# A change to a kernel

A Trainium2 kernel in Tile. Each change is traced through the code before it is run; then its result is given, and at the end why.

## The inputs

From the reference program:

~~~python
D_MODEL = 1024
BATCH = 1
SEQ = 512
DEPTH = 1
HEAD_DIM = 64
N_FOX_HEADS = 8
N_SB_HEADS = 8
FOX_WIDTH = N_FOX_HEADS * HEAD_DIM
SB_WIDTH = N_SB_HEADS * HEAD_DIM
IN_COLS = 3 * FOX_WIDTH + N_FOX_HEADS + 3 * SB_WIDTH + 2 * D_MODEL
D_FF = 2816
CONV_WIDTH = 3
Q_BLOCK = 128
LN_EPS = 1e-5
N_MOD = 6
DEEPNORM_ALPHA = (2.0 * DEPTH) ** 0.25
DEEPNORM_BETA = (8.0 * DEPTH) ** -0.25
ATTN_SCALE = HEAD_DIM ** -0.5
kernel_name = "fox_stickbreak_gated_hybrid_deepnorm_adaln"
_drawn_inputs = setup_inputs
def setup_inputs(seed: int = 0) -> dict:
    key = jax.random.key(seed)
    ks = jax.random.split(key, 17)
    f32 = jnp.float32
    d = D_MODEL
    nrm = lambda k, shape, s: jax.random.normal(k, shape, f32) * s
    return {
        "x": nrm(ks[0], (BATCH, SEQ, d), 1.0),
        "c": nrm(ks[1], (BATCH, d), 1.0),
        "w_ada": nrm(ks[2], (d, N_MOD * d), 0.1 * d ** -0.5),
        "b_ada": nrm(ks[3], (N_MOD * d,), 0.01),
        "w_in": nrm(ks[4], (d, IN_COLS), d ** -0.5),
        "b_forget": jnp.linspace(1.0, 5.0, N_FOX_HEADS, dtype=f32) + nrm(ks[5], (N_FOX_HEADS,), 0.1),
        "w_fox_proj": nrm(ks[6], (FOX_WIDTH, d), FOX_WIDTH ** -0.5),
        "w_sb_proj": nrm(ks[7], (SB_WIDTH, d), SB_WIDTH ** -0.5),
        "w_o": nrm(ks[8], (d, d), DEEPNORM_BETA * d ** -0.5),
        "ln1_g": 1.0 + nrm(ks[9], (d,), 0.02),
        "ln1_b": nrm(ks[10], (d,), 0.02),
        "w_up": nrm(ks[11], (d, 2 * D_FF), d ** -0.5),
        "conv_w": nrm(ks[12], (CONV_WIDTH, 2 * D_FF), CONV_WIDTH ** -0.5),
        "conv_b": nrm(ks[13], (2 * D_FF,), 0.01),
        "w_down": nrm(ks[14], (D_FF, d), DEEPNORM_BETA * D_FF ** -0.5),
        "ln2_g": 1.0 + nrm(ks[15], (d,), 0.02),
        "ln2_b": nrm(ks[16], (d,), 0.02),
    }
def setup_inputs(seed=0):
    import zlib
    import numpy as np
    out = dict(_drawn_inputs(seed))
    spreads = {}
    factors = {'b_ada': 6.635,
     'ln1_g': 2.728,
     'ln1_b': 2.798,
     'conv_b': 8.0,
     'ln2_g': 2.859,
     'ln2_b': 2.858}
    for name, (base, spread) in spreads.items():
        noise = np.random.default_rng([zlib.crc32(name.encode()), seed]).standard_normal(out[name].shape)
        drawn = base * np.exp(spread * noise) if base else spread * noise
        out[name] = __import__('jax').numpy.asarray(drawn.astype(out[name].dtype))
    for name, factor in factors.items():
        out[name] = (out[name] * factor).astype(out[name].dtype)
    return out
~~~

## The kernel

This version passes the check below. Parts that the changes do not touch are left out, as marked.

~~~python
from contextlib import ExitStack
import concourse.bass as bass
import concourse.tile as tile
from concourse import mybir
from concourse.masks import make_identity
from concourse._compat import with_exitstack
F32 = mybir.dt.float32
F32R = mybir.dt.float32r
BF16 = mybir.dt.bfloat16
AF = mybir.ActivationFunctionType
ALU = mybir.AluOpType
AX = mybir.AxisListType
PSUM = bass.MemoryType.PSUM
P = 128
T = 512
D = 1024
KT = D // P
NB = T // P
DFF = 2816
FT = DFF // P
FP = FT // 2
H = T // 2
NH = 8
ALPHA = 2.0 ** 0.25
EPS = 1e-5
NEG = -1.0e30
W1C = 904
NG = 5
PAIRS = [(1, p) for p in range(4)] + [(0, p) for p in range(4)]
TILES = [(c, p) for p in range(1, 8) for c in "qk"]
TILES += [("sb", j) for j in range(NG, KT)] + [("fox", j) for j in range(KT)]
NZ = 58
LOADS = 5
WBUFS = 3
AHEAD = 2
NSPLIT = 3
LATE = 8
ROWS = (3, 4)
EARLY = 2
GS = 7
SS = 10
GTILES = (3, 5, 7, 8, 12, 16, 20, 24)
WARM = 5, 3, 1
CUT = 5
FILL = (15, 18, 18), (11, 11, 11)
@with_exitstack
def layer_kernel(ctx: ExitStack, tc: tile.TileContext, out, xT, x, c8, wa0, wa1, bcol, w1, wct, wv, bf,
                 wp, wo, lncol, lnrow, wup, cwb, wdp):
    nc = tc.nc
    ctx.enter_context(tc.manual_schedule(engines={nc.sync.engine}))
    V, S, G, PE = nc.vector, nc.scalar, nc.gpsimd, nc.tensor
    cons = ctx.enter_context(tc.tile_pool(name="cons", bufs=1))
    t13 = [tc.dram_tile([P, 1024], F32, name=f"t13_{p}") for p in range(FP)]
    wgt = [tc.dram_tile([P, 512], F32, name=f"wgt_{q}") for q in range(FP)]
    t24 = tc.dram_tile([P, 1024], F32, name="t24")
    grow = [tc.dram_tile([1, D], F32, name=f"grow{i}") for i in range(2)]
    st1 = ExitStack()
    stg = ctx.enter_context(tc.tile_pool(name="stg", bufs=1))
    pp = ctx.enter_context(tc.tile_pool(name="pp", bufs=8, space=PSUM))
    zp = ctx.enter_context(tc.tile_pool(name="zp", bufs=1))
    pre = st1.enter_context(tc.tile_pool(name="pre", bufs=1))
    st0 = ExitStack()
    early = st0.enter_context(tc.tile_pool(name="early", bufs=1))
    cnt, state = [0], {"load": 0, "proc": 0}
    def nm(s):
        cnt[0] += 1
        return f"{s}_{cnt[0]}"
    def bank():
        return pp.tile([P, 512], F32, name=nm("ps"), tag="ps")
    def paced(start, after):
        d = mybir.DependencyInfo(mybir.DependencyClass.Sync, mybir.DependencyReason.DATA)
        tc.add_manual_dep(start.ins, after.ins.name, d, reason="paced")
    def const(shape, dt, s):
        return cons.tile(shape, dt, name=s, tag=s)
    def fl(ap):
        return ap.bitcast(F32)
    def hi_of(o, i, scale=1.0):
        S.activation(o, i, AF.Copy, scale=scale)
    def lo_of(o, i, hi):
        state["read"] = V.tensor_tensor(o, i, fl(hi), ALU.subtract)
        return state["read"]
    def preset(shape, dt, s):
        return pre.tile(shape, dt, name=s, tag=s)
    cbc = preset([P, D], F32, "cbc")
    crow = early.tile([P, P], F32, name="crow", tag="crow")
    c8s = early.tile([KT, P], F32, name="c8s", tag="c8s")
# ... lines 87 to 89 left out
    warm = early.tile([P, 512], BF16, name="warm", tag="warm")
# ... lines 91 to 93 left out
    sel = early.tile([P, KT], BF16, name="sel", tag="sel")
# ... lines 95 to 100 left out
    s3 = early.tile([P, KT], F32, name="s3", tag="s3")
    V.tensor_tensor(s3, ident[:, 0:KT], ident[:, 32:40], ALU.add)
    s = V.tensor_tensor(sel, s3, ident[:, 64:72], ALU.add)
    def top_half(ap):
        return ap.bitcast(BF16).rearrange("p (c t) -> p c t", t=2)[:, :, 1]
# ... lines 106 to 117 left out
    G.affine_select(tri, tri, pattern=[[-1, P]], compare_op=ALU.is_ge, fill=NEG, base=0, channel_multiplier=1)
# ... lines 119 to 128 left out
    def z(dt, s, shape=(P, 512)):
        return zp.tile(list(shape), dt, name=nm(s), tag="z", bufs=NZ)
    def mm3(ps, wh, wl, ah, al, first, last):
        PE.matmul(ps, wh, ah, start=first, stop=False)
        PE.matmul(ps, wh, al, start=False, stop=False)
        return PE.matmul(ps, wl, ah, start=False, stop=last)
    reads, held, pins, convs = [], [], {}, []
    items, depth = [], [LOADS - 1]
    def add_item(src, proc, cols=1024):
        items.append([src, proc, cols, None, None])
        return len(items) - 1
    def weights(i, ahead=AHEAD):
        while state["load"] < min(len(items), i + depth[0]):
            it = items[state["load"]]
            if it[2] == 512:
                late = state.get("late")
                it[3] = late.tile([P, 512], F32, name=nm("rl"), tag="rl", bufs=4) if late else z(F32, "rs")
            else:
                it[3] = stg.tile([P, 1024], F32, name=nm("raw"), tag="raw", bufs=LOADS)
            c = 0
            for src in it[0] if isinstance(it[0], list) else [it[0]]:
                w = src.shape[-1]
                d = nc.sync.dma_start(it[3][:, c : c + w], src)
                c += w
                if depth[0] < LOADS and state["load"] >= depth[0]:
                    if reads[state["load"] - depth[0]] is None:
                        release()
                    paced(d, reads[state["load"] - depth[0]])
            if len(it) > 5:
                G.dma_start(it[3], it[5], accum_op=ALU.add)
            state["load"] += 1
            while state["proc"] <= state["load"] - depth[0]:
                process()
        while state["proc"] < min(len(items), i + 1 + ahead):
            process()
        return items[i][4]
    def release():
        while held:
            k = held.pop(0)
            with tc.issue_after(state["read"].ins):
                items[k][1](items[k][3])
            reads[k] = state["read"]
    def process():
        it = items[state["proc"]]
        if state["proc"] in pins:
            state["lopin"] = pins[state["proc"]]()
        if getattr(it[1], "late", False):
            held.append(state["proc"])
            state["proc"] += 1
            reads.append(None)
            return
        if state["proc"] < EARLY:
            with tc.issue_after(state["k" if state["proc"] else "after"].ins):
                it[4] = it[1](it[3])
        else:
            it[4] = it[1](it[3])
        state["proc"] += 1
        reads.append(state["read"])
        release()
    def split_proc(r, cols=1024):
        h = stg.tile([P, 1024], F32R, name=nm("wh"), tag="wh", bufs=WBUFS)
        l = stg.tile([P, 1024], F32R, name=nm("wl"), tag="wl", bufs=WBUFS)
        state["hi"] = S.activation(h[:, 0:cols], r[:, 0:cols], AF.Copy)
        lo_of(l[:, 0:cols], r[:, 0:cols], h[:, 0:cols])
        return h, l
# ... lines 194 to 196 left out
    fpad = early.tile([P, KT, P], F32R, name="fpad", tag="fpad")
    with tc.issue_after(g.ins):
        G.memset(fl(fpad), 0.0)
    def heat(n):
        return [PE.matmul(grp[5], warm[:, 0:P], warm, start=True, stop=True) for _ in range(n)]
# ... lines 202 to 205 left out
    with tc.issue_after(m.ins):
        heat(WARM[1])
    def mod_sum(w, col, wt, c, e, by=None):
        o = modr[:, w, col, e : e + 1]
        state["read"] = V.scalar_tensor_tensor(wt[:, c], wt[:, c], 1.0, cbc[:, c] if by is None else by, ALU.mult, ALU.mult, accum_out=o)
        return state["read"]
    def mod_col(w, col, wt):
        mod_sum(w, col, wt, slice(0, D), 0)
        b, o = bcols[:, w, col : col + 1], modc[:, w, col : col + 1]
        return V.tensor_tensor(o, modr[:, w, col, 0:1], b, ALU.add)
    x0 = early.tile([P, 512], F32, name="x0", tag="x0")
    def first_load(j):
        wa = [early.tile([P, D], F32, name=nm("wa"), tag="wa", bufs=5) for _ in range(2)]
        r = stg.tile([P, 1024], F32, name=nm("raw"), tag="raw", bufs=LOADS)
# ... lines 220 to 257 left out
    def first_split(j):
        r = pend[j][2]
        h = stg.tile([P, 1024], F32R, name=nm("wh"), tag="wh", bufs=WBUFS)
        l = stg.tile([P, 1024], F32R, name=nm("wl"), tag="wl", bufs=WBUFS)
        if j:
            hi_of(h[:, 0:W1C], r[:, 0:W1C])
        else:
            state["h"] = S.activation(h[:, 0:384], r[:, 0:384], AF.Copy)
        pend[j][2:] = [h, l, r]
    def first_pad(j):
        h, l, r = pend[j][2:]
        if j == 0:
            c = slice(384, W1C)
            lo_of(l[:, c], r[:, c], h[:, c])
        f = slice(W1C - NH, W1C)
        hi_of(fpad[:, j, 0:NH], r[:, f])
        state["after"] = lo_of(fpad[:, j, 64 : 64 + NH], r[:, f], h[:, f])
# ... lines 275 to 307 left out
    def first_ops(j, g):
        h, l = pend[j][2:4]
        a, b = uh[j], ul[j]
        if g == 7:
            return [(fpad[:, j, :], a), (fpad[:, j, :], b)]
        c = slice(g * P, (g + 1) * P)
        return [(h[:, c], a), (l[:, c], a), (h[:, c], b)]
    def first_mm(j, gs):
        ops = [(g, n, m) for g in gs for n, m in enumerate(first_ops(j, g))]
        if j < KT - 1:
            rank = (0, 2, 4, 1, 3, 5)
            ops.sort(key=(lambda o: rank[o[1]] + 3 * (o[0] > 2) if o[0] < 5 else o[1] + 3 * (o[0] == 7)) if j == 0 else lambda o: o[1] + 3 * (o[0] == 7))
        for g, n, (w, u) in ops:
            PE.matmul(grp[g], w, u, start=j == 0 and n == 0, stop=j == KT - 1 and n == (1 if g == 7 else 2))
# ... lines 322 to 344 left out
    att = st2.enter_context(tc.tile_pool(name="att", bufs=1, reuse_waits="tile"))
    OFS = ((0, 0), (2, 0), (0, 128), (1, 0))
    SEG = (((0, 128), (128, 512)), ((0, 512),), ((0, 256),))
    ptc = [[att.tile([P, 384], F32R, name=f"ptc{i}{e}", tag=f"ptc{i}{e}") for e in range(2)] for i in range(2)]
    s2t = [att.tile([P, 512], F32R, name=f"s2_{i}", tag=f"s2_{i}") for i in range(4)]
    m2t = [att.tile([P, 512], F32R, name=f"m2_{i}", tag=f"m2_{i}") for i in range(4)]
# ... lines 351 to 354 left out
    chi = att.tile([NH, 2, 512], F32R, name="chi", tag="chi")
    fq = [z(F32, "fq", (NH, 512)) for i in range(2)]
    def forget_evac():
        S.activation(fq[0], grp[7][64 : 64 + NH, :], AF.Copy)
        V.scalar_tensor_tensor(fq[1], grp[7][0:NH, :], bfs, fq[0], ALU.add, ALU.add)
    def forget(after):
        with tc.issue_after(after.ins):
            S.activation(fq[0], fq[1], AF.Abs)
# ... lines 363 to 373 left out
    def decay_rows(h):
        n = slot_free(idx(0, h))
        if h < 4:
            G.memset(fl(m2t[n][64:68, :]), 1.0)
        G.dma_start(s2t[n][66:68, :], chi[h : h + 1, :, :])
        G.dma_start(m2t[n][64:66, :], chi[h : h + 1, :, :])
# ... lines 380 to 382 left out
    def slot_free(n):
        assert n < 4 or n - 4 in scored
        return n % 4
    def idx(br, h):
        return h if br == 1 else NH + h
# ... lines 388 to 419 left out
    def v_evac(br, j, half, ps):
        vv = z(F32R, "vv")
        v3 = vv.rearrange("s (p q d) -> s p q d", q=4, d=64)
        p3 = ps[:, half * 256 : (half + 1) * 256].rearrange("s (p q d) -> s p q d", q=2, d=64)
        hi_of(v3[:, :, 0::3, :], p3)
        lo_of(v3[:, :, 1:3, :], p3, v3[:, :, 0::3, :])
        vt[(br, j, half)] = vv
    def v_part(br, h, j):
        o = ((h // 2) % 2) * 256 + (h % 2) * P
        return vt[(br, j, h // 4)][:, o : o + P]
    vbk, vfi = {}, []
    def v_proc(r):
        h, l = split_proc(r)
        items[vfi[0]].append(state["hi"])
        return h, l
    def vgroup(br, q, n):
        if q == 0:
            vbk[br] = [bank() for _ in range(NB)]
        ps = vbk[br]
# ... lines 439 to 442 left out
        for k, j in kj:
# ... lines 444 to 446 left out
            PE.matmul(ps[j], uh[k][:, tb], l[:, c], start=False, stop=False)
            PE.matmul(ps[j], ul[k][:, tb], h[:, c], start=False, stop=k == KT - 1)
            if k == KT - 1:
                for half in range(2):
                    v_evac(br, j, half, ps[j])
            yield 3
    def proj(n, after):
        ps = bank()
        h, l = weights(n)
        for k in range(KT):
            c = slice(k * P, (k + 1) * P)
            mm3(ps, h[:, c], l[:, c], uh[k], ul[k], k == 0, k == KT - 1)
            yield 3
        after(ps)
    def stage_a(br, h):
        d = hd[(br, h)]
        bk = [bank(), bank(), bank()]
        def scores(i):
            b, o = OFS[i]
            w = (i + 1) * P
            tb = slice(i * P, (i + 1) * P)
            PE.matmul(bk[b][:, o : o + w], d["s1"][:, tb], d["m1"][:, 0:w], start=True, stop=False)
            PE.matmul(bk[b][:, o : o + w], d["s2"][:, tb], d["m2"][:, 0:w], start=False, stop=True)
        for i in (0, 2, 1, 3):
            scores(i)
        pt = [z(F32, "pt"), z(F32, "pt"), z(F32, "pt")]
        if br == 0:
            sm = att.tile([P, 12], F32, name=nm("sm"), tag="sm", bufs=3)
            for i in (0, 2, 1, 3):
                b, o = OFS[i]
                c = slice(o, o + (i + 1) * P)
                n, m = pt[b][:, c], mska[:, (3 - i) * P : 512]
                V.tensor_tensor_reduce(n, bk[b][:, c], m, -1.0, -NEG, ALU.add, ALU.min, sm[:, i : i + 1])
                S.activation(n, n, AF.Exp, scale=-1.0, bias=sm[:, i : i + 1], accum_out=sm[:, 4 + i : 5 + i])
            V.reciprocal(sm[:, 8:12], sm[:, 4:8])
            for i in (0, 2, 1, 3):
                b, o = OFS[i]
                c = slice(o, o + (i + 1) * P)
                V.tensor_scalar_mul(pt[b][:, c], pt[b][:, c], sm[:, 8 + i : 9 + i])
        else:
            for b in (0, 2, 1):
                w = SEG[b][-1][1]
                om = z(F32, "om")
                S.activation(om[:, 0:w], bk[b][:, 0:w], AF.Sigmoid, scale=-1.0)
                d["last"] = S.activation(pt[b][:, 0:w], bk[b][:, 0:w], AF.Sigmoid)
                G.memset(pt[b][:, SEG[b][0][1] - 1 : w : 384], 0.0)
                for s, e in SEG[b]:
                    d0 = om[:, s + 1 : e][:, ::-1]
                    V.tensor_tensor_scan(d0, d0, dg[:, 513 - (e - s) : 512][:, ::-1], 0.0, ALU.mult, ALU.max)
                    G.tensor_tensor(pt[b][:, s : e - 1], pt[b][:, s : e - 1], om[:, s + 1 : e], ALU.mult)
        d["pt"] = pt
        scored.add(idx(br, h))
        if br == 0 and h + 4 < NH:
            decay_rows(h + 4)
        if br == 1 and h >= 4 and gated:
            decay_rows(h - 4)
    TRL = (((0, 0), (0, 1), (0, 2), (0, 3)), ((1, 1), (1, 2), (1, 3)), ((3, 3), (2, 2), (2, 3)))
# ... lines 504 to 522 left out
    AVL = ((0, 0, 0, 0, 512), (1, 1, 0, 128, 384), (2, 2, 128, 256, 256), (3, 2, 0, 384, 128))
# ... lines 524 to 526 left out
        ps = bank()
        for a, src in enumerate((d["ph"], d["pl"])):
# ... lines 529 to 541 left out
    gt = [None, None]
    def ada_proc(n):
        def f(r):
            with tc.issue_after(state["turn" if n >= 24 else "read"].ins):
                mod_sum((4, 2, 3, 5)[n // 8], n % 8, r, slice(0, D), 0)
        f.late = n < 24
        return f
    def ada_done(n):
        weights(n, 0)
        release()
        yield 0
    def gate_rows(n, eng):
        i, j0, j1 = ((0, 0, KT), (1, 4, KT), (1, 0, 4))[n]
        if gt[i] is None:
            gt[i] = cons.tile([P, D], F32, name=f"gt{i}", tag="gt")
# ... lines 557 to 560 left out
        for b in range(4):
            eng.dma_start(row[:, b, :], t[32 * b : 32 * b + j1 - j0, :])
        yield 0
        eng.dma_start(gt[i][:, c], grow[i][:, c].broadcast_to([P, (j1 - j0) * P]))
        yield 0
    sg, ma, wps = {}, {}, {}
    def gate_after(br, j):
        def f(ps):
            sg[(br, j)] = z(F32, "sg")
            S.activation(sg[(br, j)], ps, AF.Sigmoid)
        return f
    def bproj(br, j, n, after):
        ps = bank()
        h, l = weights(n)
        for q in range(4):
            c = slice(((j % 2) * 4 + q) * P, ((j % 2) * 4 + q + 1) * P)
            mm3(ps, h[:, c], l[:, c], yh[(br, q)], yl[(br, q)], q == 0, q == 3)
            yield 3
        m = sg.pop((br, j))
        V.tensor_tensor(m, ps, m, ALU.mult)
        after(m)
    woh, wol = [], []
    def wo_proc(r):
        V.tensor_tensor(r, r, gt[0], ALU.mult)
        h = [z(F32R, "woh") for _ in range(2)]
        l = [z(F32R, "wol") for _ in range(2)]
        for e in range(2):
            c = slice(e * 512, (e + 1) * 512)
            hi_of(h[e], r[:, c])
            lo_of(l[e], r[:, c], h[e])
        woh.append(h)
        wol.append(l)
    def wdc_proc(r):
        h = [z(F32R, "wdh") for _ in range(2)]
        l = [z(F32R, "wdl") for _ in range(2)]
        for e in range(2):
            c = slice(e * 512, (e + 1) * 512)
            state["last"] = S.activation(h[e], r[:, c], AF.Copy)
            lo_of(l[e], r[:, c], h[e])
        return h, l
    def split_cols(cols):
        def f(r):
            return split_proc(r, cols)
        return f
    stream, sums = [], []
    adas = [0]
    skip = [0]
    def add_ada(n=1):
        for _ in range(n):
            if skip[0]:
                skip[0] -= 1
            elif adas[0] < 24:
                add_item(wa1[adas[0]], ada_proc(adas[0]))
                adas[0] += 1
                if adas[0] == 8:
                    stream.append((ada_done, (len(items) - 1,)))
                    sums.append([len(stream) + 3, (0, G)])
    marks = {}
    seq = PAIRS
    def add_proj(n, after):
        stream.append((proj, (add_item(wct[TILES.index(n)], split_proc), after)))
        flush_sum(len(stream))
    def flush_sum(n):
        if sums and n >= sums[0][0]:
            stream.append((gate_rows, sums.pop(0)[1]))
    wpi = {}
    def add_bproj(br, j, after):
        if j % 2 == 0:
            wpi[br] = add_item(wp[br, j // 2], split_proc)
        stream.append((bproj, (br, j, wpi[br], after)))
    def add_pair(p):
        br, pr = seq[p]
        for c, ev in (("q", q_evac), ("k", k_evac)):
            if (c, p) in TILES:
                add_proj((c, p), lambda ps, ev=ev: ev(br, pr, ps))
                marks[(p, c)] = len(stream)
                add_ada(p > 1)
    def add_values(br, ada):
        for j in range(4):
            late = br == 0 and j == 2
            n = add_item(wv[br, j], v_proc if late else split_proc)
            if late:
                vfi.append(n)
            stream.append((vgroup, (br, j, n)))
            add_ada(ada)
    def add_gate(br, j):
        add_proj(("sb" if br == 1 else "fox", j), gate_after(br, j))
        add_ada()
# ... lines 649 to 654 left out
    add_pair(3)
    add_gate(1, gb.pop(0))
    add_pair(4)
    marks["vf"] = len(stream) + 2
    add_values(0, 0)
    add_gate(1, gb.pop(0))
    add_pair(5)
    marks["y1"] = len(stream)
    bj = list(range(KT))
    for p, nb in (6, 3), (7, 5):
        add_pair(p)
        for _ in range(nb):
            j = bj.pop(0)
            add_bproj(1, j, lambda m, j=j: ma.__setitem__(j, m))
    mh, ml = [], []
    def merge(j):
        def f(m):
            V.tensor_tensor(m, m, ma[j], ALU.add)
            a, b = z(F32R, "mh"), z(F32R, "ml")
            hi_of(a, m)
            lo_of(b, m, a)
            mh.append(a)
            ml.append(b)
        return f
    wos = [0]
    def add_wo():
        if wos[0] < KT:
            add_item(wo[wos[0]], wo_proc)
            wos[0] += 1
    for j in range(3):
        add_gate(0, j)
    marks["y0"] = len(stream)
    flush_sum(1 << 30)
    for j in range(KT):
        add_bproj(0, j, merge(j))
        if j < 5:
            add_wo()
        if j + 3 < KT:
            add_gate(0, j + 3)
    skip[0] = 0
    add_ada(24 - adas[0])
    while wos[0] < KT:
        add_wo()
    last_wo = len(items) - 1
    cur = {"n": 0, "g": None}
    lim = [0]
    def fill(n):
        while n > 0:
            if cur["g"] is None:
                if cur["n"] >= lim[0]:
                    return
                f, a = stream[cur["n"]]
                cur["g"] = f(*a)
            try:
                n -= next(cur["g"])
            except StopIteration:
                cur["g"] = None
                cur["n"] += 1
    def fill_to(mark):
        while cur["n"] < mark:
            fill(3)
# ... lines 716 to 730 left out
    last = hd[heads[1]]['last']
# ... lines 732 to 756 left out
    depth[0] = LOADS
    st2.close()
    st1.close()
    lnp = ctx.enter_context(tc.tile_pool(name="lnp", bufs=1))
    st3 = ExitStack()
    u2p = st3.enter_context(tc.tile_pool(name="u2p", bufs=1, reuse_waits="tile"))
    u2h = u2p.tile([P, KT, 512], F32R, name="u2h", tag="u2h")
    u2l = u2p.tile([P, KT, 512], F32R, name="u2l", tag="u2l")
# ... lines 765 to 774 left out
    def ln_stats(st):
        mv = cons.tile([P, 8], F32, name=nm("mv"), tag="mv", bufs=2)
        V.bn_aggr(mv[:, 0:2], st)
        v, s, y, t = mv[:, 2:3], mv[:, 3:4], mv[:, 4:5], mv[:, 5:6]
        S.activation(s, mv[:, 1:2], AF.Sqrt, bias=epsc)
        V.tensor_scalar_add(v, mv[:, 1:2], EPS)
        V.reciprocal(y, s)
        V.scalar_tensor_tensor(t, y, y, v, ALU.mult, ALU.mult)
        V.scalar_tensor_tensor(y, t, -3.0, y, ALU.add, ALU.mult)
        return mv[:, 0:1], y
    def ln_row(n):
        t = [z(F32, "lnr") for _ in range(2)]
        for e in range(2):
            nc.sync.dma_start(t[e], lnrow[n : n + 1, e * 512 : (e + 1) * 512].broadcast_to([P, 512]))
        if n % 2 == 0:
            for e in range(2):
                S.activation(t[e], t[e], AF.Copy, scale=-0.5 * ALPHA)
        else:
            for e in range(2):
                S.activation(t[e], t[e], AF.Copy, scale=ALPHA)
        return t
    cw = const([P, 2 * FT, 4], F32, "cw")
    nc.sync.dma_start(cw, cwb)
    x1 = []
    lnr = []
    o_st = {}
    def o_mm(i, ks):
        tb = slice(i * P, (i + 1) * P)
        if i not in o_st:
            xn = [z(F32, "xn") for _ in range(2)]
            for e in range(2):
                nc.sync.dma_start(xn[e], x[tb, e * 512 : (e + 1) * 512])
            o_st[i] = xn, [bank(), bank()]
        ps2 = o_st[i][1]
        for e in range(2):
            for k in ks:
                PE.matmul(ps2[e], mh[k][:, tb], woh[k][e], start=k == 0, stop=False)
                PE.matmul(ps2[e], mh[k][:, tb], wol[k][e], start=False, stop=False)
                PE.matmul(ps2[e], ml[k][:, tb], woh[k][e], start=False, stop=k == KT - 1)
    def o_norm(i):
        xn, ps2 = o_st.pop(i)
        st = cons.tile([P, 2, 6], F32, name=nm("st"), tag="st", bufs=2)
        for e in range(2):
            ps = ps2[e]
            V.scalar_tensor_tensor(xn[e], xn[e], ALPHA, ps, ALU.mult, ALU.add)
            V.bn_stats(st[:, e, :], xn[e])
        mu, rs = ln_stats(st)
        for e in range(2):
            V.tensor_scalar(xn[e], xn[e], mu, rs, ALU.subtract, ALU.mult)
        x1.append(xn)
    def o_turn(i):
        tb = slice(i * P, (i + 1) * P)
        xn = x1[i]
        pts = [bank(), bank()]
        ufs = [z(F32, "uf2"), z(F32, "uf2")]
        for e in range(2):
            for q in range(4):
                PE.transpose(pts[e][:, q * P : (q + 1) * P], xn[e][:, q * P : (q + 1) * P], ident)
        for q in range(4):
            c = slice(q * P, (q + 1) * P)
            S.activation(ufs[0][:, c], pts[0][:, c], AF.Identity, bias=bm[:, q : q + 1], scale=gm[:, q : q + 1])
            V.tensor_scalar(ufs[1][:, c], pts[1][:, c], gm[:, q + 4 : q + 5], bm[:, q + 4 : q + 5], ALU.mult, ALU.add)
        for e in range(2):
            uf = ufs[e].rearrange("p (a b) -> p a b", b=P)
            hi_of(u2h[:, 4 * e : 4 * e + 4, tb], uf)
            state["turn"] = lo_of(u2l[:, 4 * e : 4 * e + 4, tb], uf, u2h[:, 4 * e : 4 * e + 4, tb])
    def o_x1(i, e):
        if not lnr:
            lnr.extend([ln_row(0), ln_row(1)])
        V.tensor_tensor(x1[i][e], x1[i][e], lnr[0][e], ALU.mult)
        V.tensor_tensor(x1[i][e], x1[i][e], lnr[1][e], ALU.add)
    def raw_proc(r):
        return r
    def halves_proc(r):
        h, l = z(F32R, "wdh"), z(F32R, "wdl")
        hi_of(h, r[:, 0:512])
        pin = state.pop("lopin", None)
        if pin:
            with tc.issue_after(pin.ins):
                lo_of(l, r[:, 0:512], h)
        else:
            lo_of(l, r[:, 0:512], h)
        return h, l
    def pair_proc(p):
        def f(r):
            b = items[pi[p][0]][4]
            if p > 1:
                g = z(F32, "wg")
                V.tensor_tensor(g, r[:, 0:512], gt[1][:, 512:1024], ALU.mult)
            V.tensor_tensor(r[:, 0:512], r[:, 0:512], b[:, 0:512], ALU.add)
            V.tensor_tensor(r[:, 512:1024], r[:, 512:1024], r[:, 0:512], ALU.add)
            w = wdc_proc(r)
            if p > 1:
                V.tensor_tensor(b[:, 0:512], b[:, 0:512], gt[1][:, 512:1024], ALU.mult)
            with tc.issue_after(state["last"].ins):
                S.dma_start(t13[p], b)
                if p > 1:
                    S.dma_start(wgt[p], g)
            return w
        return f
    def last_sums(r):
        t1, t3, b22 = [items[k][4] for k in li[0:3]]
        g = z(F32, "wg")
        V.tensor_tensor(g, b22, gt[1][:, 512:1024], ALU.mult)
        V.tensor_tensor(b22, b22, t1, ALU.add)
        V.tensor_tensor(r, r, b22, ALU.add)
        V.tensor_tensor(t1, t1, gt[1][:, 512:1024], ALU.mult)
        with tc.issue_after(state["last"].ins):
            for d, t in ((t13[FP - 1][:, 512:1024], t3), (wgt[FP - 1], g), (t24[:, 0:512], b22), (t24[:, 512:1024], r), (t13[FP - 1][:, 0:512], t1)):
                G.dma_start(d, t)
    def scale_proc(dst):
        def f(r):
            V.tensor_tensor(r, r, gt[1][:, 512:1024], ALU.mult)
            G.dma_start(dst, r)
        return f
    wui, pi, wai, li = [], [[] for _ in range(FP)], {}, []
    def add_pair_items(p):
        pi[p].append(add_item(wdp[p][:, 0:1024], raw_proc))
        items[-1].append(wdp[p][:, 512:1536])
        pi[p].append(add_item(wdp[p][:, 0:512], halves_proc))
    def add_pair_sums(p):
        pi[p].append(add_item(wdp[p][:, 1024:2048], pair_proc(p)))
# ... lines 897 to 918 left out
    def add_late():
        if len(cli) < LATE:
            cli.append(add_item(wgt[FP - LATE + len(cli)], halves_proc, 512))
    def add_two(n, src, p, end):
        ws = [src(q) for q in range(p, min(p + 2, end))]
        n.append(add_item(ws, split_cols(512 * len(ws))))
# ... lines 925 to 940 left out
    def up_mm(ps, h, l, ts):
        for k in range(KT):
            c = slice(k * P, (k + 1) * P)
            m = mm3(ps[:, ts], h[:, c], l[:, c], u2h[:, k, ts], u2l[:, k, ts], k == 0, k == KT - 1)
        return m
    for ks in (range(CUT), range(CUT, KT)):
        for i in range(2):
            o_mm(i, ks)
            if ks[-1] == KT - 1:
                o_norm(i)
    for i in range(2, NB):
        o_mm(i, range(KT))
        o_norm(i)
        for t in ((0, 1), (2,))[i - 2]:
            o_turn(t)
    weights(wui[0], 0)
    bks = [bank() for n in range(NSPLIT)]
    for n in range(NSPLIT):
        wt = weights(wui[n], 1 if n + 1 < NSPLIT else 0)
        up_mm(bks[n], wt[0], wt[1], slice(0, 256))
        if n == NSPLIT - 2:
            o_turn(3)
    hs, ops, s4s = [], [], []
    lo, hi = slice(0, H), slice(H, T)
    top = [slice(i * P, (i + 1) * P) for i in range(2)]
    bot = [slice(H + i * P, H + (i + 1) * P) for i in range(2)]
    def halves(a):
        t = z(F32R, "hv")
        hi_of(t[:, lo], a)
        lo_of(t[:, hi], a, t[:, lo])
        return t
    def ready(p):
        ops[p][2] = [halves(ops[p][2][:, c]) for c in (lo, hi)]
    def blocks(e, o):
# ... lines 975 to 977 left out
        s4 = s4s[-1][:, lo if len(ops) % 2 == 0 else hi]
# ... lines 979 to 995 left out
        yield
    def product(ps, ah, al, bh, bl, first, last, onto=False):
        PE.matmul(ps, ah, bh, start=first, stop=False, skip_group_check=onto)
        PE.matmul(ps, ah, bl, start=False, stop=False, skip_group_check=onto)
        return PE.matmul(ps, al, bh, start=False, stop=last, skip_group_check=onto)
# ... lines 1001 to 1008 left out
        ends = p == 0, p == FP - 1
# ... lines 1010 to 1017 left out
    for n in range(2 * FT):
# ... lines 1019 to 1037 left out
        if n == 24:
            for i in range(2):
                lnr2.append(lnp.tile([P, D], F32, name=f"ln2_{i}", tag=f"ln2_{i}"))
# ... lines 1041 to 1047 left out
        S.activation(t, ps, AF.Identity, bias=cw[:, n, 3:4], scale=cw[:, n, 2:3])
# ... lines 1049 to 1064 left out
    fin = ctx.enter_context(tc.tile_pool(name="fin", bufs=1, reuse_waits="tile"))
    def fine(s):
        return fin.tile([P, 512], F32, name=nm(s), tag="fz", bufs=10)
# ... lines 1068 to 1070 left out
    def half(w, e):
        return [t[:, e * 512 : (e + 1) * 512] for t in w]
    def fold(i, e, t, src, op=ALU.add):
        V.tensor_tensor(t, src, (g0, g1)[e], ALU.mult)
        V.tensor_tensor(r[i][e], r[i][e], t, op)
    def stat_tile():
        return cons.tile([P, 3, 6], F32, name=nm("st"), tag="st3", bufs=2)
    def tail(i, st, pieces, eng):
        tb = slice(i * P, (i + 1) * P)
        mu, rs = ln_stats(st[:, 0 : len(pieces), :])
        for e, c0, c1 in pieces:
            c = slice(e * 512 + c0, e * 512 + c1)
            v = r[i][e][:, c0:c1]
            V.scalar_tensor_tensor(v, v, mu, lnr[0][:, c], ALU.subtract, ALU.mult)
        for e, c0, c1 in pieces:
            c = slice(e * 512 + c0, e * 512 + c1)
            v = r[i][e][:, c0:c1]
            V.scalar_tensor_tensor(v, v, rs, lnr[1][:, c], ALU.mult, ALU.add)
            eng.dma_start(out[tb, c], v)
    p1, u2, q1, u3, tm = [[fine(n) for _ in range(2)] for n in ("p1", "u2", "q1", "u3", "tm")]
    def phase(ps, idx, end, take, mark, fresh=True):
        for n, k in enumerate(idx):
            w = weights(k)
            ts = [(a, p, take(p)) for a, p in enumerate(range(2 * n, min(end, 2 * n + 2)))]
            ops_in = [(i, t) for i in range(2) for t in ts] if n == 0 else [(i, t) for t in ts for i in range(2)]
            for i, (a, p, t) in ops_in:
                product(ps[i], t[:, top[i]], t[:, bot[i]], *half(w, a), fresh and p == 0, p == FP - 1, not fresh)
            mark(n)
    def g_part(c):
        def f(p):
            t = ops[p][2][c]
            ops[p][2][c] = None
            return t
        return f
# ... lines 1105 to 1120 left out
    def v_mark(n):
        for p in range(max(SS, 2 * n), min(FP, 2 * n + 2)):
            ops[p][3] = halves(ops[p][3])
        if n in (0, 1):
            for a, b, c in zip((u3, q1)[n], (u2, u3)[n], (Z, Z2)[n]):
                V.tensor_tensor(a, b, c, ALU.add)
        if n in (2, 3):
            fold(n - 2, 0, q1[n - 2], q1[n - 2])
        if n in (4, 5):
            fold(n - 4, 1, u3[n - 4], u3[n - 4], ALU.subtract)
    def first_rows(i):
        st = stat_tile()
        for e in range(2):
            V.bn_stats(st[:, e, :], r[i][e])
        tb = slice(i * P, (i + 1) * P)
        mu, rs = ln_stats(st[:, 0:2, :])
        for e in range(2):
            c, v = slice(e * 512, (e + 1) * 512), r[i][e]
            V.scalar_tensor_tensor(v, v, mu, lnr[0][:, c], ALU.subtract, ALU.mult)
            S.activation(v, v, AF.Copy, scale=rs)
            G.dma_start(out[tb, c], v, accum_op=ALU.add)
    def x_mark(n):
        if n in ROWS:
            i = ROWS.index(n)
            V.tensor_tensor(r[i][1], r[i][1], W1[i], ALU.subtract)
            first_rows(i)
    Y, Z2, P1 = yz
    lnr = lnr2
    Z = [bank() for _ in range(2)]
# ... lines 1150 to 1153 left out
    sts = [cons.tile([P, 3, 6], F32, name=nm("st"), tag="st4", bufs=2) for _ in range(2)]
    def w_mark(n):
        if n == 0:
            for i in range(2):
                fold(2 + i, 0, p1[i], P1[i])
                V.bn_stats(sts[i][:, 0, :], r[2 + i][0])
# ... lines 1160 to 1179 left out
def _pack(inputs):
# ... lines 1181 to 1195 left out
    def col(kind, n):
        if kind in ("sb", "fox"):
            return (4104 if kind == "sb" else 3080) + n * P
        br, p = PAIRS[n]
        return 1544 * br + 512 * "qkv".index(kind) + p * P
    first = [w_in[:, s : s + P] for s in [col("q", 0), col("k", 0)] + [col("sb", j) for j in range(NG)]]
    cols = np.concatenate(first + [w_in[:, 1536:1544]], axis=1)
    r["w1"] = c(cols.reshape(KT, P, W1C))
    wv = np.stack([w_in[:, 1024:1536], w_in[:, 2568:3080]])
    r["wv"] = c(wv.reshape(2, 4, 2, P, 512).transpose(0, 1, 3, 2, 4).reshape(2, 4, P, D))
    starts = [col(*t) for t in TILES]
    r["wct"] = c(np.stack([w_in[:, s : s + P].reshape(KT, P, P).transpose(1, 0, 2).reshape(P, D) for s in starts]))
    r["bf"] = c(a["b_forget"].reshape(NH, 1))
    wpj = np.stack([a["w_fox_proj"], a["w_sb_proj"]]).reshape(2, 4, P, 4, 2, P)
    r["wp"] = c(wpj.transpose(0, 3, 2, 4, 1, 5).reshape(2, 4, P, D))
    r["wo"] = c(a["w_o"].reshape(KT, P, D))
    r["lncol"] = c(np.stack([a["ln1_g"].reshape(KT, P), a["ln1_b"].reshape(KT, P)]).transpose(2, 0, 1))
    r["lnrow"] = c(np.stack([a["ln1_g"], a["ln1_b"], a["ln2_g"], a["ln2_b"]]))
    wu = a["w_up"].reshape(KT, P, 2, FT, P)
    r["wup"] = c(wu.transpose(3, 2, 1, 0, 4).reshape(2 * FT, P, D))
    cwb = np.concatenate([a["conv_w"], a["conv_b"][None]], axis=0).reshape(4, 2, FT, P)
    r["cwb"] = c(cwb.transpose(3, 2, 1, 0).reshape(P, 2 * FT, 4))
    wd = a["w_down"].reshape(FP, 2, P, 2, 512)
    b11, b12, b21, b22 = [wd[:, m, :, n] for m in range(2) for n in range(2)]
    r["wdp"] = c(np.concatenate([b11, b12, b22, b21], axis=2))
    return r
_NAMES = ["xT", "x", "c8", "wa0", "wa1", "bcol", "w1", "wct", "wv", "bf", "wp", "wo", "lncol", "lnrow",
          "wup", "cwb", "wdp"]
def kernel(**inputs):
# ... lines 1225 to 1230 left out
    for n in _NAMES:
        v = packed[n]
        arrays[f"in_{n}"] = v
        args.append(nc.dram_tensor(f"in_{n}", v.shape, mybir.dt.from_np(v.dtype), kind="ExternalInput").ap())
    o = nc.dram_tensor("out_0", (T, D), F32, kind="ExternalOutput").ap()
# ... lines 1236 to 1240 left out
~~~

## The check

Each version is built for the chip and then run in the instruction-level simulator with its race detector on. The run must end, and the outputs must be finite and agree with the reference within bounds. A version can fail by a data race, a semaphore race, a deadlock, NaN or inf, wrong values, a read of memory that it has not written, or a refusal by the build. The simulator fills memory that was never written with NaN and refuses most reads of bytes that still belong to an earlier tile. Tile gives a tile its slot at its first write; tiles of one tag take their slots in the order in which the code first writes them, while other ready work may be reordered; a deadlock over slots is found when the kernel is built.

## Change 1, to the kernel above

~~~diff
--- before.py
+++ after.py
@@ -41,7 +41,7 @@
 SS = 10
 GTILES = (3, 5, 7, 8, 12, 16, 20, 24)
 WARM = 5, 3, 1
-CUT = 5
+JO = (0, 4, 1, 5, 2, 6, 3, 7)
 FILL = (15, 18, 18), (11, 11, 11)
 @with_exitstack
 def layer_kernel(ctx: ExitStack, tc: tile.TileContext, out, xT, x, c8, wa0, wa1, bcol, w1, wct, wv, bf,
@@ -53,6 +53,8 @@
     t13 = [tc.dram_tile([P, 1024], F32, name=f"t13_{p}") for p in range(FP)]
     wgt = [tc.dram_tile([P, 512], F32, name=f"wgt_{q}") for q in range(FP)]
     t24 = tc.dram_tile([P, 1024], F32, name="t24")
+    swo = [tc.dram_tile([P, 2048], F32, name=f"swo_{p}") for p in range(4)]
+    two = [tc.dram_tile([P, 2048], F32, name=f"two_{p}") for p in range(4)]
     grow = [tc.dram_tile([1, D], F32, name=f"grow{i}") for i in range(2)]
     st1 = ExitStack()
     stg = ctx.enter_context(tc.tile_pool(name="stg", bufs=1))
@@ -133,7 +135,7 @@
         PE.matmul(ps, wh, al, start=False, stop=False)
         return PE.matmul(ps, wl, ah, start=False, stop=last)
     reads, held, pins, convs = [], [], {}, []
-    items, depth = [], [LOADS - 1]
+    items, depth, ring, live = [], [LOADS - 1], {}, set()
     def add_item(src, proc, cols=1024):
         items.append([src, proc, cols, None, None])
         return len(items) - 1
@@ -160,8 +162,15 @@
             while state["proc"] <= state["load"] - depth[0]:
                 process()
         while state["proc"] < min(len(items), i + 1 + ahead):
+            if state["proc"] > i and state["proc"] in ring and len(live) == WBUFS:
+                break
             process()
         return items[i][4]
+    def used(i):
+        if i in ring:
+            ring[i] -= 1
+            if ring[i] == 0:
+                live.remove(i)
     def release():
         while held:
             k = held.pop(0)
@@ -170,6 +179,8 @@
             reads[k] = state["read"]
     def process():
         it = items[state["proc"]]
+        if state["proc"] in ring:
+            live.add(state["proc"])
         if state["proc"] in pins:
             state["lopin"] = pins[state["proc"]]()
         if getattr(it[1], "late", False):
@@ -457,6 +468,7 @@
             c = slice(k * P, (k + 1) * P)
             mm3(ps, h[:, c], l[:, c], uh[k], ul[k], k == 0, k == KT - 1)
             yield 3
+        used(n)
         after(ps)
     def stage_a(br, h):
         d = hd[(br, h)]
@@ -569,27 +581,50 @@
             sg[(br, j)] = z(F32, "sg")
             S.activation(sg[(br, j)], ps, AF.Sigmoid)
         return f
-    def bproj(br, j, n, after):
+    def bproj(br, j, n, after, b):
         ps = bank()
         h, l = weights(n)
         for q in range(4):
-            c = slice(((j % 2) * 4 + q) * P, ((j % 2) * 4 + q + 1) * P)
+            c = slice((b * 4 + q) * P, (b * 4 + q + 1) * P)
             mm3(ps, h[:, c], l[:, c], yh[(br, q)], yl[(br, q)], q == 0, q == 3)
             yield 3
+        used(n)
         m = sg.pop((br, j))
         V.tensor_tensor(m, ps, m, ALU.mult)
         after(m)
-    woh, wol = [], []
-    def wo_proc(r):
-        V.tensor_tensor(r, r, gt[0], ALU.mult)
-        h = [z(F32R, "woh") for _ in range(2)]
-        l = [z(F32R, "wol") for _ in range(2)]
-        for e in range(2):
-            c = slice(e * 512, (e + 1) * 512)
-            hi_of(h[e], r[:, c])
-            lo_of(l[e], r[:, c], h[e])
-        woh.append(h)
-        wol.append(l)
+    woh, wol = {}, {}
+    def scale_a(p):
+        def f(r):
+            G.tensor_tensor(r, r, gt[0], ALU.mult)
+            G.dma_start(swo[p][:, 0:1024], r)
+            return r
+        return f
+    def scale_b(p, k):
+        def f(r):
+            a, lo, hi = items[k][4], slice(0, 512), slice(512, 1024)
+            G.tensor_tensor(r[:, lo], r[:, lo], gt[0][:, hi], ALU.mult)
+            G.tensor_tensor(r[:, hi], r[:, hi], gt[0][:, lo], ALU.mult)
+            G.dma_start(swo[p][:, 1024:2048], r)
+            G.tensor_tensor(a[:, lo], a[:, lo], a[:, hi], ALU.add)
+            G.tensor_tensor(a[:, hi], a[:, hi], r[:, lo], ALU.add)
+            G.dma_start(two[p][:, 1024:2048], a)
+            G.tensor_tensor(r[:, lo], r[:, lo], a[:, lo], ALU.add)
+            G.tensor_tensor(r[:, hi], r[:, hi], r[:, lo], ALU.add)
+            G.dma_start(two[p][:, 0:1024], r)
+        return f
+    def add_scale(p):
+        add_item(wo[p][:, 0:1024], scale_a(p))
+        add_item(wo[p][:, 1024:2048], scale_b(p, len(items) - 1))
+    def wo_proc(k, order):
+        def f(r):
+            h, l = [None, None], [None, None]
+            for n, c in enumerate(order):
+                s = slice(n * 512, (n + 1) * 512)
+                h[c], l[c] = z(F32R, "woh"), z(F32R, "wol")
+                hi_of(h[c], r[:, s])
+                lo_of(l[c], r[:, s], h[c])
+            woh[k], wol[k] = h, l
+        return f
     def wdc_proc(r):
         h = [z(F32R, "wdh") for _ in range(2)]
         l = [z(F32R, "wdl") for _ in range(2)]
@@ -617,17 +652,22 @@
                     sums.append([len(stream) + 3, (0, G)])
     marks = {}
     seq = PAIRS
+    def add_ring(src, users=1):
+        n = add_item(src, split_proc)
+        ring[n] = users
+        return n
     def add_proj(n, after):
-        stream.append((proj, (add_item(wct[TILES.index(n)], split_proc), after)))
+        w = wct[TILES.index(n)]
+        stream.append((proj, (add_ring(w), after)))
         flush_sum(len(stream))
     def flush_sum(n):
         if sums and n >= sums[0][0]:
             stream.append((gate_rows, sums.pop(0)[1]))
     wpi = {}
-    def add_bproj(br, j, after):
-        if j % 2 == 0:
-            wpi[br] = add_item(wp[br, j // 2], split_proc)
-        stream.append((bproj, (br, j, wpi[br], after)))
+    def add_bproj(br, n, after):
+        if n % 2 == 0:
+            wpi[br] = add_ring(wp[br, n // 2], 2)
+        stream.append((bproj, (br, JO[n] if br == 0 else n, wpi[br], after, n % 2)))
     def add_pair(p):
         br, pr = seq[p]
         for c, ev in (("q", q_evac), ("k", k_evac)):
@@ -663,39 +703,114 @@
     bj = list(range(KT))
     for p, nb in (6, 3), (7, 5):
         add_pair(p)
+        add_scale(p - 6)
         for _ in range(nb):
             j = bj.pop(0)
             add_bproj(1, j, lambda m, j=j: ma.__setitem__(j, m))
-    mh, ml = [], []
+    mh, ml, mraw, so, ob = {}, {}, {}, {}, []
+    b0, b1 = slice(0, P), slice(P, 2 * P)
     def merge(j):
         def f(m):
             V.tensor_tensor(m, m, ma[j], ALU.add)
-            a, b = z(F32R, "mh"), z(F32R, "ml")
-            hi_of(a, m)
-            lo_of(b, m, a)
-            mh.append(a)
-            ml.append(b)
+            mh[j], ml[j] = z(F32R, "mh"), z(F32R, "ml")
+            hi_of(mh[j], m)
+            lo_of(ml[j], m, mh[j])
+            mraw[j] = m
+            if j >= 4:
+                wo_sums(j - 4)
         return f
-    wos = [0]
-    def add_wo():
-        if wos[0] < KT:
-            add_item(wo[wos[0]], wo_proc)
-            wos[0] += 1
-    for j in range(3):
-        add_gate(0, j)
+    def wo_sums(p):
+        a, o = mraw.pop(p), mraw.pop(p + 4)
+        s, h, l = z(F32, "os"), z(F32R, "oh"), z(F32R, "ol")
+        c = [slice(q * P, (q + 1) * P) for q in range(4)]
+        V.tensor_tensor(s[:, c[0]], a[:, b1], a[:, b0], ALU.subtract)
+        V.tensor_tensor(s[:, c[1]], o[:, b0], a[:, b0], ALU.subtract)
+        V.tensor_tensor(s[:, c[2]], s[:, c[1]], a[:, b1], ALU.add)
+        V.tensor_tensor(s[:, c[3]], s[:, c[2]], o[:, b1], ALU.subtract)
+        hi_of(h, s)
+        lo_of(l, s, h)
+        so[p] = [(h[:, q], l[:, q]) for q in c]
+    def wo_mm(ps, a, b, first, last, onto=False):
+        PE.matmul(ps, a[0], b[0], start=first, stop=False, skip_group_check=onto)
+        PE.matmul(ps, a[0], b[1], start=False, stop=False, skip_group_check=onto)
+        PE.matmul(ps, a[1], b[0], start=False, stop=last, skip_group_check=onto)
+    def wo_five(p, ta, tb):
+        if p == 0:
+            ob.extend(bank() for _ in range(5))
+        lo, hi, ends = slice(0, 512), slice(512, 1024), (p == 0, p == 3)
+        h, l = weights(ta, 3)
+        pa, y, z2, zz, w = ob
+        todo = [(y, so[p][2], (h[:, lo], l[:, lo])), (z2, (mh[p + 4][:, b0], ml[p + 4][:, b0]), (h[:, hi], l[:, hi])),
+                (pa, (mh[p][:, b1], ml[p][:, b1]), (woh[p][0], wol[p][0]))]
+        for n in (0, 1, 2) if p < 3 else (0, 2, 1):
+            wo_mm(*todo[n], *ends)
+            yield 3
+        used(ta)
+        h, l = weights(tb, 3)
+        for ps, a, c in ((zz, 0, hi), (w, 1, lo)):
+            wo_mm(ps, so[p][a], (h[:, c], l[:, c]), *ends)
+            yield 3
+        used(tb)
+    def add_five(p):
+        ta, tb = add_ring(two[p][:, 0:1024]), add_ring(two[p][:, 1024:2048])
+        stream.append((wo_five, (p, ta, tb)))
+    def add_wo(p, n):
+        add_item(swo[p][:, n * 1024 : (n + 1) * 1024], wo_proc(p + 4 * n, ((0, 1), (1, 0))[n]))
+    def rest(i, ks):
+        o_mm(i, ks)
+        yield 0
+    for n in range(3):
+        add_gate(0, JO[n])
+        if n:
+            add_scale(n + 1)
     marks["y0"] = len(stream)
     flush_sum(1 << 30)
-    for j in range(KT):
-        add_bproj(0, j, merge(j))
-        if j < 5:
-            add_wo()
-        if j + 3 < KT:
-            add_gate(0, j + 3)
+    def add_b(n):
+        add_bproj(0, n, merge(JO[n]))
+    def add_g(n):
+        add_gate(0, JO[n])
     skip[0] = 0
+    add_b(0)
+    add_g(3)
+    add_wo(0, 0)
+    add_b(1)
+    add_g(4)
+    add_five(0)
+    add_b(2)
+    add_wo(1, 0)
+    add_g(5)
+    add_b(3)
+    add_g(6)
+    add_five(1)
+    add_wo(2, 0)
+    add_g(7)
     add_ada(24 - adas[0])
-    while wos[0] < KT:
-        add_wo()
+    add_b(4)
+    add_wo(3, 0)
+    add_b(5)
+    add_wo(0, 1)
+    add_b(6)
+    add_wo(1, 1)
+    add_b(7)
+    add_five(2)
+    add_wo(2, 1)
+    stream.append((rest, (2, range(3))))
+    add_five(3)
+    add_wo(3, 1)
     last_wo = len(items) - 1
+    o_st = {}
+    def o_rows(i):
+        xn = [z(F32, "xn") for _ in range(2)]
+        for e in range(2):
+            nc.sync.dma_start(xn[e], x[i * P : (i + 1) * P, e * 512 : (e + 1) * 512])
+        return xn
+    def o_mm(i, ks):
+        tb = slice(i * P, (i + 1) * P)
+        if i not in o_st:
+            o_st[i] = [bank(), bank()], o_rows(i)
+        for e in range(2):
+            for k in ks:
+                wo_mm(o_st[i][0][e], (mh[k][:, tb], ml[k][:, tb]), (woh[k][e], wol[k][e]), k == 0, k == KT - 1)
     cur = {"n": 0, "g": None}
     lim = [0]
     def fill(n):
@@ -797,26 +912,13 @@
     nc.sync.dma_start(cw, cwb)
     x1 = []
     lnr = []
-    o_st = {}
-    def o_mm(i, ks):
-        tb = slice(i * P, (i + 1) * P)
-        if i not in o_st:
-            xn = [z(F32, "xn") for _ in range(2)]
+    def o_norm(i, xn=None):
+        st = cons.tile([P, 2, 6], F32, name=nm("st"), tag="st", bufs=2)
+        if xn is None:
+            ps2, xn = o_st.pop(i)
             for e in range(2):
-                nc.sync.dma_start(xn[e], x[tb, e * 512 : (e + 1) * 512])
-            o_st[i] = xn, [bank(), bank()]
-        ps2 = o_st[i][1]
+                V.scalar_tensor_tensor(xn[e], xn[e], ALPHA, ps2[e], ALU.mult, ALU.add)
         for e in range(2):
-            for k in ks:
-                PE.matmul(ps2[e], mh[k][:, tb], woh[k][e], start=k == 0, stop=False)
-                PE.matmul(ps2[e], mh[k][:, tb], wol[k][e], start=False, stop=False)
-                PE.matmul(ps2[e], ml[k][:, tb], woh[k][e], start=False, stop=k == KT - 1)
-    def o_norm(i):
-        xn, ps2 = o_st.pop(i)
-        st = cons.tile([P, 2, 6], F32, name=nm("st"), tag="st", bufs=2)
-        for e in range(2):
-            ps = ps2[e]
-            V.scalar_tensor_tensor(xn[e], xn[e], ALPHA, ps, ALU.mult, ALU.add)
             V.bn_stats(st[:, e, :], xn[e])
         mu, rs = ln_stats(st)
         for e in range(2):
@@ -943,13 +1045,28 @@
             c = slice(k * P, (k + 1) * P)
             m = mm3(ps[:, ts], h[:, c], l[:, c], u2h[:, k, ts], u2l[:, k, ts], k == 0, k == KT - 1)
         return m
-    for ks in (range(CUT), range(CUT, KT)):
-        for i in range(2):
-            o_mm(i, ks)
-            if ks[-1] == KT - 1:
-                o_norm(i)
+    xa, xb = o_rows(0), o_rows(1)
+    pa, y, z2, zz, w = ob
+    p1, u2, u3 = [z(F32, s) for s in ("op1", "ou2", "ou3")]
+    S.activation(p1, pa, AF.Copy)
+    V.tensor_tensor(u2, p1, y, ALU.subtract)
+    V.tensor_tensor(u3, u2, zz, ALU.add)
+    V.scalar_tensor_tensor(xa[0], xa[0], ALPHA, z2, ALU.mult, ALU.add)
+    V.scalar_tensor_tensor(xa[1], xa[1], ALPHA, u3, ALU.mult, ALU.subtract)
+    V.tensor_tensor(xa[0], xa[0], u3, ALU.add)
+    V.tensor_tensor(xa[1], xa[1], w, ALU.subtract)
+    o_norm(0, xa)
+    V.scalar_tensor_tensor(xb[1], xb[1], ALPHA, u2, ALU.mult, ALU.subtract)
+    o_mm(2, range(3, 4))
+    for k in range(4):
+        wo_mm(pa, (mh[k + 4][:, b1], ml[k + 4][:, b1]), (woh[k + 4][0], wol[k + 4][0]), False, k == 3, True)
+    for k in range(4):
+        wo_mm(w, so[k][3], (woh[k + 4][1], wol[k + 4][1]), False, k == 3, True)
+    V.scalar_tensor_tensor(xb[0], xb[0], ALPHA, pa, ALU.mult, ALU.add)
+    V.tensor_tensor(xb[1], xb[1], w, ALU.subtract)
+    o_norm(1, xb)
     for i in range(2, NB):
-        o_mm(i, range(KT))
+        o_mm(i, range(4 if i == 2 else 0, KT))
         o_norm(i)
         for t in ((0, 1), (2,))[i - 2]:
             o_turn(t)
@@ -1206,9 +1323,11 @@
     starts = [col(*t) for t in TILES]
     r["wct"] = c(np.stack([w_in[:, s : s + P].reshape(KT, P, P).transpose(1, 0, 2).reshape(P, D) for s in starts]))
     r["bf"] = c(a["b_forget"].reshape(NH, 1))
-    wpj = np.stack([a["w_fox_proj"], a["w_sb_proj"]]).reshape(2, 4, P, 4, 2, P)
+    perm = a["w_fox_proj"].reshape(4 * P, KT, P)[:, list(JO)].reshape(4 * P, D)
+    wpj = np.stack([perm, a["w_sb_proj"]]).reshape(2, 4, P, 4, 2, P)
     r["wp"] = c(wpj.transpose(0, 3, 2, 4, 1, 5).reshape(2, 4, P, D))
-    r["wo"] = c(a["w_o"].reshape(KT, P, D))
+    w4 = a["w_o"].reshape(2, 4, P, 2, 512)
+    r["wo"] = c(np.concatenate([w4[0, :, :, 0], w4[0, :, :, 1], w4[1, :, :, 1], w4[1, :, :, 0]], axis=2))
     r["lncol"] = c(np.stack([a["ln1_g"].reshape(KT, P), a["ln1_b"].reshape(KT, P)]).transpose(2, 0, 1))
     r["lnrow"] = c(np.stack([a["ln1_g"], a["ln1_b"], a["ln2_g"], a["ln2_b"]]))
     wu = a["w_up"].reshape(KT, P, 2, FT, P)
~~~

### Trace

1. Hunks in order.
   - Constants: `CUT` goes, `JO` arrives. `swo` and `two` are four [128,2048] DRAM tiles each.
   - `weights`, `process`, `used`: `ring` and `live` cap read-ahead on tags "wh"/"wl" (`WBUFS = 3`).
   - `bproj` gains `b`. `scale_a`, `scale_b` and `wo_proc` split w_o handling through DRAM (raw slots, tag "z").
   - Stream: new order, `wo_sums`, `wo_five` with five long-lived "ps" banks, and `rest`.
   - `o_norm` and the row-block code: rows 0 and 1 come from the five banks, rows 2 and 3 by direct products.
   - `_pack`: the fox projection is permuted by `JO`; "wo" becomes [4,128,2048].

2. Weight forms. With B11, B12, B21, B22 as blocks of a k pair (p, p+4), packed `wo[p]` is [B11, B12, B22, B21]. `scale_a` multiplies [B11, B12] by `gt[0]`. `scale_b` multiplies B22 by the `hi` half and B21 by the `lo` half, which are the right columns. Then a = [B11+B12, B12+B22] goes to `two[p][:, 1024:2048]`, and r = [T2, T4] goes to columns 0:1024, where T2 = B11+B12+B22 and T4 = T2+B21. `scale_b(p, len(items) - 1)` is evaluated after the first `add_item`, so k names the `scale_a` item.

3. Products. With A11, A21 from m[p] and A12, A22 from m[p+4], `wo_sums` makes s0 = A21−A11, s1 = A12−A11, s2 = s1+A21, s3 = s2−A22. The banks hold y = s2·T2, z2 = A12·T4, pa = A21·B11, zz = s0(B12+B22), w = s1(B11+B12).
   - u2 = pa − y = −A21(B12+B22) + A11·T2 − A12·T2, and u3 = u2+zz = A11·B11 − A12·T2.
   - xa[0] adds z2+u3 = A11·B11 + A12·B21. Correct.
   - xa[1] adds −u3−w = A11·B12 + A12·B22. Correct.
   - xb[0] adds pa + A22·B21. Correct.
   - xb[1] adds −u2−w−s3·B22 = A21·B12 + A22·B22. Correct.
   
   `wo_proc(p + 4, (1, 0))` reads [B22, B21] and stores B22 under column 1, so `woh[k + 4][1]` is B22 as needed.

4. Permutation. `perm` places original column tile `JO[n]` at n; `bproj` takes half `n % 2` of pair n//2 and pops `sg[(0, JO[n])]`, while `add_gate(0, JO[n])` made that key. `merge(JO[n])` sees 0,4,1,5,..., so `wo_sums(j - 4)` finds both raws. The sb side passes n itself and is unpermuted.

5. Could a load of `swo`/`two` be traced before its write? Loading item X requires `proc` to be at least X−depth+1. Pair 3's scale items are followed by wp, g3, swo0, g4, ta0, tb0, wp1, swo1 and more before `swo[3]` is named. Pair 2's are earlier still, and pairs 0 and 1 were handled with the sb projections. Every write is traced first, and Tile orders DRAM tiles as it does for `t13`.

6. Raw slots. `scale_b` keeps `scale_a`'s raw tile (slot of item a). Load a+5 is the first that may need that slot; with depth 4, `proc` ≥ a+2 by then, so `scale_b` has been traced. The in-place adds wait for the `swo` DMA, a tracked write-after-read. `state["read"]` stays stale after a scale item, which makes `paced` weaker; the slot release still guards the bytes.

7. Ring by hand. b0: wp0, g3. At g3: {wp0, g3}. After g3 and b1: empty. At g4: {g4, ta0}. Five(0): used(g4) leaves ta0, tb0 and wp1 make three, then used(ta0) admits g5. At g5, g6 makes three and ta1 meets `break`; b3 empties wp1 and g6 admits ta1, tb1. Late: {ta2, tb2, ta3}, then {tb2, ta3, tb3}. Never above three, and forced processing stops at i because loads reach i+depth only.

8. Is `gt[0]` a tile when `scale_a(0)` is called, at about k6? It is set by `gate_rows`, queued by the eighth ada item. The visible adds by pair 4 are pair 3 (2), a gate (1), pair 4 (2); hidden lines hold at least pair 2's and a gate. With those, eight are reached by pair 4 and the flush falls well before pair 6. The rest of those lines is left out, so this cannot be settled further.

9. PSUM. `ob` holds five of eight banks after five(0); gates and `bproj` rotate through three; `rest` takes two, making seven. Do later `onto` matmuls lose sums? Only `p == 0` has start=True in each bank, and no other group shares the bank. The Trainium skill's PSUM page says the written bits stay until the next first matmul there and that engine reads do not change them. So adding to pa after ScalarE read it, and to w after VectorE, accumulates; Tile orders those reads before the writes. Each VectorE instruction has one PSUM operand, as the same page demands, since `p1` is copied first. Pool operands are all SBUF.

10. Tag "z", `NZ = 58`. At the end of the stream: woh/wol 32, mh/ml 16, oh/ol 8, `rest`'s xn 2, in all 58. Then `xa, xb` want four more, and p1, u2, u3 three. Does this deadlock? In code order nothing frees: oh/ol wait for s3·B22, which waits for w to be read through xa; woh is wanted by o_mm(3).

11. Following it: tags keep first-write order, but other ready work may move. o_mm(2) for k 3..7 needs no new z tile. Its VectorE `scalar_tensor_tensor` in `o_norm(2)` needs xn, loaded on sync before xa, and writes no `st`. That frees two banks; with the eighth, three are free, and the next "ps" tiles are o_mm(3)'s two. All its operands exist. After it, woh/wol[0..3] (16 tiles) and mh/ml[0..3] (8) have no reader left, so xa, xb, p1, u2, u3 get slots. Sync sits at xa meanwhile, and nothing in this chain needs a later sync load. So a way out exists, if the scheduler reaches that far; no printed line caps it.

12. Mid-stream z check, before b6: mh/ml 12, oh/ol 6, woh/wol 24, ma 2, sg 2, plus eight yh/yl if those are z tiles, 54. b7's three sum tiles come after its matmuls, which need no z slot and free yh/yl. It fits.

13. Tail of the diff. `o_st` is [banks, rows], popped in that order; `x1` receives 0,1,2,3. Reassigned `p1`, `u2`, `u3` are rebound by the later `fine` line before use, and `z` is not overwritten. `woh[k + 4]` for k=3 comes from the last item, processed by `weights(tb, 3)` of five(3) because it is not in `ring`.

14. Weighing. Values, DRAM order, banks and ring close. Two risks remain: slots in tag "z" at `xa` (an outcome D if the scheduler cannot run o_mm(3) first), and `gt[0]` timing behind unseen lines. The riskiest new access is the write of `xa`; it closes through `o_mm(2 ...)`, the first line of `o_norm(2)` and o_mm(3). The forecast is a pass, with deadlock as the main alternative.

Verdict before the run: it passes the check (chance of passing: 64 in 100).

### Result

The version deadlocked.

~~~text
DeadlockException: Deadlock detected!
Tile xn_740_3660 (needed by I-3662, InstDMACopy from kernel.py::805) is waiting for a slot of tag 'z' of pool 'zp' (bufs=58); all of that tag's slots are held by mh_601_3069, mh_611_3126, mh_645_3244, mh_654_3298, mh_690_3447, mh_693_3466, mh_710_3516, mh_713_3535, ml_602_3070, ml_612_3127, ml_646_3245, ml_655_3299, ml_691_3448, ml_694_3467, ml_711_3517, ml_714_3536, oh_614_3131, oh_657_3303, oh_696_3471, oh_716_3540, ol_615_3132, ol_658_3304, ol_697_3472, ol_717_3541, woh_605_3076, woh_607_3080, woh_636_3198, woh_638_3202, woh_667_3350, woh_669_3354, woh_679_3388, woh_681_3392, woh_686_3425,  [cut]
If the tiles on a line above must be live at the same time, raise bufs= for their tag or give some of them another tag.
  line 1355, in kernel: with _tile.TileContext(nc) as tc:
~~~

## Trying a fix

The message says that an `xn` tile loaded in `o_rows` waits for tag `z`, whose 58 slots are all held. Step 10's count holds: `woh`/`wol` 32, `mh`/`ml` 16, `oh`/`ol` 8, and likely `rest`'s two `xn` in the cut part. Step 11's way out fails: `o_turn(0)` and `o_turn(1)` write their `bank()` tiles before those of `o_mm(3)`, and their transposes need `xa` and `xb`. The reads that allow the last products, which would free `oh`/`ol`, need `xa`, `p1`, `u2` and `u3`. The line `xa, xb = o_rows(0), o_rows(1)` set this off. A repair must supply `xa` two slots, keep the temporaries off `z`, and ask for `xb` after `oh`/`ol` are read. Block 2's rows are idle until `o_norm(2)`, and "wh"/"wl" have room once the ring drains.

~~~diff
--- before.py
+++ after.py
@@ -808,8 +808,8 @@
         tb = slice(i * P, (i + 1) * P)
         if i not in o_st:
-            o_st[i] = [bank(), bank()], o_rows(i)
+            o_st[i] = [bank(), bank()]
         for e in range(2):
             for k in ks:
-                wo_mm(o_st[i][0][e], (mh[k][:, tb], ml[k][:, tb]), (woh[k][e], wol[k][e]), k == 0, k == KT - 1)
+                wo_mm(o_st[i][e], (mh[k][:, tb], ml[k][:, tb]), (woh[k][e], wol[k][e]), k == 0, k == KT - 1)
     cur = {"n": 0, "g": None}
     lim = [0]
@@ -916,5 +916,5 @@
         st = cons.tile([P, 2, 6], F32, name=nm("st"), tag="st", bufs=2)
         if xn is None:
-            ps2, xn = o_st.pop(i)
+            ps2, xn = o_st.pop(i), o_rows(i)
             for e in range(2):
                 V.scalar_tensor_tensor(xn[e], xn[e], ALPHA, ps2[e], ALU.mult, ALU.add)
@@ -1046,7 +1046,9 @@
             m = mm3(ps[:, ts], h[:, c], l[:, c], u2h[:, k, ts], u2l[:, k, ts], k == 0, k == KT - 1)
         return m
-    xa, xb = o_rows(0), o_rows(1)
+    xa = o_rows(0)
     pa, y, z2, zz, w = ob
-    p1, u2, u3 = [z(F32, s) for s in ("op1", "ou2", "ou3")]
+    tmph = stg.tile([P, 1024], F32, name=nm("wh"), tag="wh", bufs=WBUFS)
+    tmpl = stg.tile([P, 1024], F32, name=nm("wl"), tag="wl", bufs=WBUFS)
+    p1, u2, u3 = tmph[:, 0:512], tmph[:, 512:1024], tmpl[:, 0:512]
     S.activation(p1, pa, AF.Copy)
     V.tensor_tensor(u2, p1, y, ALU.subtract)
@@ -1057,5 +1059,4 @@
     V.tensor_tensor(xa[1], xa[1], w, ALU.subtract)
     o_norm(0, xa)
-    V.scalar_tensor_tensor(xb[1], xb[1], ALPHA, u2, ALU.mult, ALU.subtract)
     o_mm(2, range(3, 4))
     for k in range(4):
@@ -1063,4 +1064,6 @@
     for k in range(4):
         wo_mm(w, so[k][3], (woh[k + 4][1], wol[k + 4][1]), False, k == 3, True)
+    xb = o_rows(1)
+    V.scalar_tensor_tensor(xb[1], xb[1], ALPHA, u2, ALU.mult, ALU.subtract)
     V.scalar_tensor_tensor(xb[0], xb[0], ALPHA, pa, ALU.mult, ALU.add)
     V.tensor_tensor(xb[1], xb[1], w, ALU.subtract)
~~~

At `xa` tag `z` holds 56 tiles, so `xa` fits. The products with `so[k][3]` then free eight slots; `xb`, block 2's rows and two pairs of `uf2` take at most those eight before `o_mm(3)` frees the rest. The temporaries add no bytes and end before `up_mm`. The risk is left-out lines that already fill "wh" or "wl", or a later fault such as a race or wrong values that the deadlock hid. A pass is likelier than not. Chance of passing: 76 in 100.

The patched version passed the check.

The pass confirms that the deadlock is cured with all new products kept; the patched version was not run on a chip. Given up are the early load of block 2's rows, which now take their slots after `xa` and `xb`, and that of `xb`, which now asks for its slots after the last products in the code. No run tested the hunks singly, so the need for each is not proven. The room in "wh"/"wl" was a guess at left-out lines. Raising `NZ` is another place, if SBUF has room, so the words "A repair must supply" in the try are too strong: they describe one repair, not the only one.

## Why change 1 failed

The deciding rule is the given one: tiles of one tag are first written in code order, so ready work cannot overtake a blocked first write in its own tag. The kernel before the change had the same `o_turn` order, but only 48 long-lived tiles in tag "z" there, the weight halves and `mh`/`ml`, which left ten slots for the row blocks.

On a chip. The build stops while the instructions are being ordered, so no program exists and nothing reaches a chip.

The trace in hindsight. Step 10 counted correctly and saw the cycle. Step 11 then opened it falsely: "the next "ps" tiles are o_mm(3)'s two". It listed tiles of tag "z" but not those of "ps" between `o_norm(2)` and `o_mm(3)`, where `o_turn` is called for 0 and 1 and each call takes two banks. The way out that it relied on did not exist, and its "no printed line caps it" is false for the same reason.

Step 14 repeats that closing as its reason for a pass. The other risk it kept, the timing of `gt[0]`, stands unchanged in the patched version, which passed. The arithmetic in steps 3 and 12 recounts correctly. Step 13 names the wrong call, without consequence: `weights(ta, 3)` of `wo_five(3)` already processes the last item, which stands two places after `ta`.

To carry over. When a change fills a tag and the escape is that later work runs early, list in code order the tiles of every tag in which this work needs a new tile, and check that no earlier first write in those tags depends on the blocked tile.
